# A change to a kernel

A Trainium2 kernel in raw Bass. Each change is traced through the code before it is run; then its result is given, and at the end why.

## The inputs

From the reference program:

~~~python
D_MODEL = 1024
BATCH = 1
SEQ = 512
DEPTH = 2
GRID_W = 64
Q_BLOCK = 128
NORM_EPS = 1e-6
ROPE_THETA = 10000.0
HY_D = 256
HY_ORDER = 2
HY_EMB = 33
HY_BANDS = (HY_EMB - 1) // 2
HY_FILTER_HIDDEN = 64
HY_DECAY_TARGET = 1e-2
HY_FAST_DECAY_PCT = 0.3
HY_SLOW_DECAY_PCT = 1.5
GQA_HEADS = 8
GQA_KV_HEADS = 2
GQA_HEAD_DIM = 64
MLA_HEADS = 4
MLA_Q_RANK = 256
MLA_KV_RANK = 128
MLA_NOPE_DIM = 64
MLA_ROPE_DIM = 32
MLA_V_DIM = 64
D_MIX = HY_D + GQA_HEADS * GQA_HEAD_DIM + MLA_HEADS * MLA_V_DIM
D_FF = 2816
IN_SPLITS = ((HY_ORDER + 1) * HY_D, GQA_HEADS * GQA_HEAD_DIM, GQA_KV_HEADS * GQA_HEAD_DIM,
             GQA_KV_HEADS * GQA_HEAD_DIM, MLA_Q_RANK, MLA_KV_RANK, MLA_ROPE_DIM)
D_IN = 1952
kernel_name = 'hybrid_hyena_gqa_mla_encoder'
F32 = jnp.float32
~~~

The reference program's inputs, by name, type and shape:

~~~text
x: float32 [1, 512, 1024]
mix_pre_norm: float32 [2, 1024]
w_in: float32 [2, 1024, 1952]
hy_conv_w: float32 [2, 3, 768]
hy_conv_b: float32 [2, 768]
hy_filt_w1: float32 [2, 33, 64]
hy_filt_b1: float32 [2, 64]
hy_filt_freq1: float32 [2, 64]
hy_filt_w2: float32 [2, 64, 64]
hy_filt_b2: float32 [2, 64]
hy_filt_freq2: float32 [2, 64]
hy_filt_w3: float32 [2, 64, 1024]
hy_skip: float32 [2, 2, 256]
gqa_q_norm: float32 [2, 64]
gqa_k_norm: float32 [2, 64]
mla_q_a_norm: float32 [2, 256]
mla_w_uq: float32 [2, 256, 384]
mla_kv_a_norm: float32 [2, 128]
mla_w_ukv: float32 [2, 128, 512]
hy_out_norm: float32 [2, 256]
gqa_out_norm: float32 [2, 512]
mla_out_norm: float32 [2, 256]
w_out: float32 [2, 1024, 1024]
mix_post_norm: float32 [2, 1024]
ffn_pre_norm: float32 [2, 1024]
w_up: float32 [2, 1024, 5632]
ffn_conv_w: float32 [2, 3, 5632]
ffn_conv_b: float32 [2, 5632]
w_down: float32 [2, 2816, 1024]
ffn_post_norm: float32 [2, 1024]
~~~

## The kernel

This version passes the check below. Parts that the changes do not touch are left out, as marked.

~~~python
from contextlib import ExitStack
import concourse.bass as bass
import numpy as np
from concourse import mybir
F32 = mybir.dt.float32
F32R = mybir.dt.float32r
ACT = mybir.ActivationFunctionType
ALU = mybir.AluOpType
AX = mybir.AxisListType
P = 128
DM, T, DEPTH = 1024, 512, 2
DC = DM // P
TC = T // P
GRID_W = 64
EPS = 1e-6
HD, HEMB, HHID = 256, 33, 64
GH, GKV, GD = 8, 2, 64
MH, MQR, MKVR, MN, MR, MV = 4, 256, 128, 64, 32, 64
MD = MN + MR
DFF = 2816
FC = DFF // P
D_IN = 3 * HD + GH * GD + 2 * GKV * GD + MQR + MKVR + MR
NF = T // 2
WIN = -(-D_IN // P)
# ... lines 25 to 30 left out
assert C_MKR == WIN - 1 and D_IN - C_MKR * P == MR
ITEM = 8
I_OUT = WIN
I_UP = I_OUT + DC
# ... lines 35 to 40 stand in the diff
for _name, _n in (("mix_pre", DC), ("hy_w", 18), ("hy_b", 6), ("skip", 4), ("mqa", 2), ("mkva", 1),
                  ("g_out", DC), ("mix_post", DC), ("ffn_pre", DC), ("ffn_post", DC), ("gq", 1), ("gk", 1)):
# ... lines 43 to 47 left out
PML = 3 * P
# ... lines 49 to 51 left out
class Chain:
    def __init__(self, eng, sem):
        self.eng, self.sem, self.n = eng, sem, 0
    def do(self, ins):
        ins.then_inc(self.sem, 1)
        self.n += 1
# ... lines 58 to 62 left out
def build(nc, a, out):
    ctx = ExitStack()
    with ctx:
        def sb(name, shape, dt=F32, scope=ctx):
            return scope.enter_context(nc.sbuf_tensor(name, shape, dt))
        def sem(name):
            return ctx.enter_context(nc.semaphore(name))
        xT = sb("xT", [P, DC, T])
        raw = sb("raw", [P, 2, ITEM * P])
        wh = sb("wh", [P, 2, ITEM * P], F32R)
        wl = sb("wl", [P, 2, ITEM * P], F32R)
        ident = sb("ident", [P, P])
# ... lines 75 to 77 left out
        perm_m = sb("perm_m", [MD, MD])
        rope = sb("rope", [P, 4, T])
        rbc = sb("rbc", [P, T])
        std = sb("std", [P, T])
        rr = sb("rr", [P, 2, T])
        sq = sb("sq", [P, 2, T])
        acc = sb("acc", [P, T])
        yt = sb("yt", [P, 2, T])
        pad = sb("pad", [P, 2, T + 2])
# ... lines 87 to 94 stand in the diff
        with ExitStack() as s:
            gh = sb("gh", [P, DC, T], F32R, s)
            gl = sb("gl", [P, DC, T], F32R, s)
        prob = sb("prob", [P, 2, TC, T])
# ... lines 99 to 104 stand in the diff
            fprod = sb("fprod", [P, T], F32, s)
        with ExitStack() as s:
            xio = sb("xio", [P, TC, DM], F32, s)
# ... lines 108 to 118 stand in the diff
        kb = sb("kb", [P, GKV, T], F32R)
        vg = sb("vg", [P, TC, 3 * GD])
        cq = sb("cq", [P, 2, T])
        ckv = sb("ckv", [P, T])
        kr = sb("kr", [P, T])
        with ExitStack() as s:
# ... lines 125 to 140 left out
        with ExitStack() as s:
            with ExitStack() as s2:
                q2 = sb("q2", [P, 2, T], F32R, s2)
                ckh = sb("ckh", [P, T], F32R, s2)
                ckl = sb("ckl", [P, T], F32R, s2)
                cqh = sb("cqh", [P, 2, T], F32R, s2)
                cql = sb("cql", [P, 2, T], F32R, s2)
                uqr = sb("uqr", [P, 2, MH * MD], F32, s2)
                uqh = sb("uqh", [P, 2, MH * MD], F32R, s2)
                uql = sb("uql", [P, 2, MH * MD], F32R, s2)
                ukr = sb("ukr", [P, T], F32, s2)
                ukh = sb("ukh", [P, T], F32R, s2)
                ukl = sb("ukl", [P, T], F32R, s2)
# ... lines 154 to 156 left out
            mv = sb("mv", [P, TC, 2, 3 * MV], F32, s)
            probT1 = sb("probT1", [P, TC, T], F32, s)
# ... lines 159 to 165 stand in the diff
                     "evac", "conv1", "conv_done", "nsq", "nstat", "nstd", "nrm", "nperm", "roped", "vtr", "vcopy",
                     "khi", "klo",
                     "f_mm", "f_arg", "f_sin", "fc_mm", "fc_done", "fd_mm", "fd_copy", "fd_done",
                     "ha_mm", "hu_copy", "he_mm", "ho_mm", "he_copy", "h_prod", "hc_mm", "h_done",
                     "q2hi", "q2lo", "s_tile", "nmax", "p_ready", "pt_tile", "pt_act", "pt_dve", "pv", "y_head",
                     "mhi", "mlo", "kr_copy", "b7_full", "b7_free",
# ... lines 172 to 179 left out
        def one(w, lay):
            return w[bass.ds(lay, 1)]
        GROUPS = [(uc, 0, 2, 0), (qf, 0, 4, 2), (cq, 0, 2, 6)]
# ... lines 183 to 186 left out
        assert len(B7) == 2 * GH
        HEADS = GH + MH
        @block.sync
# ... lines 190 to 195 stand in the diff
            x_quarter(0)
# ... lines 197 to 207 stand in the diff
                    (PM["hy_b"], 0, a["hy_conv_b"]), (PM["skip"], 0, a["hy_skip"].rearrange("l k n -> l (k n)")),
# ... lines 209 to 214 left out
            for row, tile, v in rows:
                sp.dma_start(stage[row:row + v.shape[1] // P, tile, :, :],
                             v.rearrange("l (k p) -> k l p", p=P)).then_inc(S["par_in"], 16)
            for n, m in (("gqa_q_norm", "gq"), ("gqa_k_norm", "gk")):
# ... lines 219 to 246 stand in the diff
                sp.dma_start(TF[:], a["c_tf"]).then_inc(S["tab_in"], 16)
                sp.dma_start(TI[:], a["c_ti"]).then_inc(S["tab_in"], 16)
                with sp.Fori(4, WIN - 3, 2) as i:
                    for j in range(2):
                        item(lay, i + j, w_in[bass.ds(lay, 1), :, :, bass.ds((i + j) * P, P)])
# ... lines 252 to 271 left out
                for i in range(2):
                    item(lay, ITEMS + i, w_in[DEPTH - 1:DEPTH, :, :, i * P:(i + 1) * P])
            res = out.rearrange("b (c p) d -> p (b c) d", p=P)
            for c in range(TC):
                sp.wait_ge(S["o_copy"], 2 * c + 2)
                sp.dma_start(res[:, c, :], xio[:, c, :]).then_inc(S["out_sem"], 16)
# ... lines 278 to 291 stand in the diff
                                        ALU.subtract).then_inc(S["lo_ready"], 1)
# ... lines 293 to 299 stand in the diff
            pool.sem_inc(S["x_new"], DC)
            with pool.Fori(0, DEPTH) as lay:
                with pool.Fori(2, I_OUT - 1, 2) as n:
                    for slot in range(2):
                        lo(lay * ITEMS + n + slot, slot)
# ... lines 305 to 331 left out
        def _(act):
            A = nc.scalar.activation
            def hi(lay, n, slot):
                g = lay * ITEMS + n
                act.wait_ge(S[f"raw{slot}"], lay * (8 * ITEMS) + n * 8 + (16 - 8 * slot))
                act.wait_ge(S["pe_item"], g + 1)
                A(wh[:, slot, :], raw[:, slot, :], ACT.Copy).then_inc(S["hi_ready"], 1)
# ... lines 339 to 346 left out
            def tables(name):
                nc.scalar.preload_act_table_set(name)
            def prep(q, off):
                for c in range(DC):
# ... lines 351 to 354 left out
                    A(sq[:, c % 2, :], xT[:, c, :], ACT.Square).then_inc(S["xsq"], 1)
                act.wait_ge(S["xsq_used"], q * DC + DC)
                inverse_root(rbc[:], std[:], ps[:, 1, :], DM).then_inc(S["rbc_ready"], 1)
            def ysquare(lay, b, m):
# ... lines 359 to 361 left out
                A(sq[:, m % 2, :], ps[:, m, :], ACT.Square).then_inc(S["ysq"], 1)
                if m < 2:
                    A(yt[:, m, :], ps[:, m, :], ACT.Copy).then_inc(S["ycopy"], 1)
# ... lines 365 to 390 stand in the diff
                col = lay * PML
                def par(name, i=0):
                    return pm[:, bass.ds(col + (PM[name] + i), 1)]
                def conv1(i):
                    act.wait_ge(S["evac"], lay * WIN + i + 1)
                    A(uc[:, i, :], pad[:, i % 2, 1:T + 1], ACT.Identity, scale=par("hy_w", 6 + i),
                      bias=par("hy_b", i)).then_inc(S["conv1"], 1)
                nsq_n = [0]
                def squares(i, src):
                    act.wait_ge(S["evac"], lay * WIN + i + 1)
# ... lines 401 to 426 left out
                def u_copy(o):
                    act.wait_ge(S["ha_mm"], lay * 2 + o + 1)
                    A(ut[:].rearrange("p (b c) d -> p b (c d)", b=2), ps[:, 4:6, :], ACT.Copy).then_inc(S["hu_copy"], 1)
# ... lines 430 to 433 left out
                for t in range(WIN + 2):
# ... lines 435 to 456 left out
                    if t == 5:
# ... lines 458 to 466 stand in the diff
                    if t == C_K + 4:
                        act.wait_ge(S["h_prod"], lay * 2 + 2)
                        act.wait_ge(S["mla_in"], lay * 32 + 32)
                        q_hi(0)
                        q_hi(1)
                        for dst, src in ((uqh, uqr), (ukh, ukr)):
                            A(dst[:], src[:], ACT.Copy).then_inc(S["mhi"], 1)
                    if t == WIN:
                        act.wait_ge(S["h_done"], lay * 2 + 2)
                        act.wait_ge(S["nrm"], lay * 7 + 6)
                        A(cqh[:], cq[:], ACT.Copy).then_inc(S["mhi"], 1)
                    if t == WIN + 1:
                        act.wait_ge(S["nrm"], lay * 7 + 7)
                        A(ckh[:], ckv[:], ACT.Copy).then_inc(S["mhi"], 1)
                gsq_n = [0]
                def group_squares(g):
                    src, c0, n, _ = GROUPS[g]
                    for c in range(n):
                        k = gsq_n[0]
                        gsq_n[0] += 1
                        if k >= 2:
                            act.wait_ge(S["gsq_used"], lay * DC + k - 1)
# ... lines 489 to 494 stand in the diff
                    act.wait_ge(S["gstd"], lay * 3 + g + 1)
                def group_hi(g):
                    src, _, n, c0 = GROUPS[g]
                    for c in range(n):
                        act.wait_ge(S["y_norm"], lay * DC + c0 + c + 1)
                        A(yh[:, c0 + c, :], src[:, c, :], ACT.Copy).then_inc(S["ygh"], 1)
                def kr_copies():
                    act.wait_ge(S["roped"], lay * 6 + 6)
                    for hh in range(MH):
                        A(mkf[MN:MD, hh, :], kr[MN:MD, :], ACT.Copy).then_inc(S["kr_copy"], 1)
# ... lines 505 to 517 left out
                def denominators(h):
# ... lines 519 to 524 left out
                    inverse_root(rr[o_rows, h % 2, :], std[o_rows, :], ps[d_rows, 6, :], 1,
                                 bias=False).then_inc(S["head_inv"], 1)
                exps(0)
                for h in range(HEADS):
# ... lines 529 to 534 left out
                        denominators(h - 1)
# ... lines 536 to 551 stand in the diff
                group_squares(2)
                group_root(2)
                group_hi(2)
                for m in range(DC):
                    act.wait_ge(S["pe_item"], lay * ITEMS + I_OUT + m + 3)
# ... lines 557 to 562 left out
                with act.Fori(0, FC) as j:
                    r = lay * FC + j
                    def tap(k):
                        act.wait_ge(S["f_evac"], r * 2 + k + 3)
                        A(cv[:, k, :], pad[:, k, 1:T + 1], ACT.Identity,
                          scale=pm[:, bass.ds(col + j + (PM["ffn_w1"] + k * FC), 1)],
                          bias=pm[:, bass.ds(col + j + (PM["ffn_b"] + k * FC), 1)]).then_inc(S["f_conv1"], 1)
# ... lines 570 to 578 left out
                for m in range(DC):
# ... lines 580 to 582 left out
                    act.wait_ge(S["pe_item"], lay * ITEMS + I_DOWN + 3 * m + 2 + 3)
# ... lines 584 to 587 left out
            for c in range(TC):
                for b in range(2):
                    k = 2 * c + b
                    act.wait_ge(S["o_tr"], k + 1)
                    A(xio[:, c, b * T:(b + 1) * T], ps[:, 4 + k % 4, :], ACT.Copy).then_inc(S["o_copy"], 1)
# ... lines 593 to 604 stand in the diff
                    pe.wait_ge(S[f"x_in{c // 2}"], 16)
                if c >= 4:
                    pe.wait_ge(S["x_first"], c - 3)
                for t in range(TC):
# ... lines 609 to 620 stand in the diff
                if i >= 2:
# ... lines 622 to 629 stand in the diff
            def stat_post(lay, b):
                pe.wait_ge(S["ysq_used"], (lay * 2 + b) * DC + DC)
                pe.wait_ge(S["ycopy"], (lay * 2 + b) * 2 + 2)
                mm(ps[:, 0, :], ones[:], acc[:], start=True, stop=True).then_inc(S["stat_post"], 1)
            def tiles(lay, n, slot, bank, tile_n, rh, rl, k0, start, stop, cols=P, gate=None, ks=None):
                g = lay * ITEMS + n
                pe.wait_ge(S["hi_ready"], g + 1)
                pe.wait_ge(S["lo_ready"], g + 3)
# ... lines 638 to 648 left out
            with pe.Fori(0, DEPTH) as lay:
                def item(t):
                    if t >= 2:
                        pe.wait_ge(S["evac"], lay * WIN + t - 1)
                    cols = min(P, D_IN - t * P)
                    def gate(k):
                        if t == 0:
                            square_sum(lay * 2, k)
                            pe.wait_ge(S["gh_ready"], lay * 2 * DC + k + 1)
                            pe.wait_ge(S["gl_ready"], lay * 2 * DC + k + 1)
                    if t == 1:
                        pe.wait_ge(S["rbc_ready"], lay * 2 + 1)
                    tiles(lay, t, t % 2, t % 2, DC, gh, gl, 0, True, True, cols, gate)
# ... lines 662 to 673 stand in the diff
                        ins = mm(ps[:, b + d, :].rearrange("p (o n) -> p o n", o=2), h2[:, lo:lo + 2 * P - 1:2], w[:, d, :, :],
                                 start=True, stop=True)
                    ins.then_inc(S["fc_mm"], 1)
                def filt_spec(k):
                    b = 4 + 2 * (k % 2)
                    if k == 0:
                        pe.wait_ge(S["tab_in"], lay * 32 + 32)
# ... lines 681 to 683 left out
                    src = hsum if k < 2 else hdif
# ... lines 685 to 689 left out
                def h_turn(o):
                    if o == 0:
                        pe.wait_ge(S["fd_done"], lay * 4 + 4)
                        pe.wait_ge(S["conv_done"], lay * 6 + 2)
                    else:
                        pe.wait_ge(S["h_done"], lay * 2 + 1)
                    for j in range(4):
                        par_, c = divmod(j, 2)
                        for cc in range(2):
                            t0 = 2 * P * c + par_
                            at = (j % 2) * HD + cc * P
                            ins = nc.tensor.transpose(ps[:, 4 + j // 2, at:at + P], uc[:, cc, t0:t0 + 2 * P - 1:2], ident[:])
                    ins.then_inc(S["ha_mm"], 1)
# ... lines 703 to 711 left out
                def h_inverse(o):
                    pe.wait_ge(S["h_prod"], lay * 2 + o + 1)
                    for cc in range(2):
                        for par_ in range(2):
                            spec = fa if par_ == 0 else fb
                            for k in range(4):
                                ri, fc = divmod(k, 2)
                                lo = fc * HD + cc * P
                                ins = mm(ps[:, 6 + cc, par_ * NF:(par_ + 1) * NF], spec[:, ri, lo:lo + P],
                                         TI[:, par_, k, :], start=(k == 0), stop=(k == 3))
                    ins.then_inc(S["hc_mm"], 1)
# ... lines 723 to 729 left out
                def permute(k, src):
# ... lines 731 to 733 left out
                    mm(ps[:, 3, :], perm_g[:], src, start=True, stop=True).then_inc(S["nperm"], 1)
                item(0)
                for t in range(1, WIN + 2):
# ... lines 737 to 742 left out
                    if t == 5:
# ... lines 744 to 756 stand in the diff
                    if C_Q <= t - 1 <= C_K:
# ... lines 758 to 762 left out
                    if t == C_V + 2:
                        pe.wait_ge(S["evac"], lay * WIN + C_V + 1)
                        pe.wait_ge(S["roped"], lay * 6 + 5)
# ... lines 766 to 771 left out
                        stat(6, [1], ones, 7)
# ... lines 773 to 779 stand in the diff
                        pe.wait_ge(S["gstd"], lay * 3 + g)
                    else:
                        pe.wait_ge(S["b7_free"], lay * len(B7) + len(B7))
                    pe.wait_ge(S["gsq_used"], lay * DC + GROUPS[g][3] + n)
                    mm(ps[:, 7, :], ones[:], acc[:], start=True, stop=True).then_inc(S["gstat"], 1)
                def scores(h):
                    for qc in range(TC):
                        cols = slice(qc * P, (qc + 1) * P)
                        if h == 0:
                            if qc == 0:
                                pe.wait_ge(S["evac"], lay * WIN + WIN)
# ... lines 791 to 797 stand in the diff
                            if qc == 0:
# ... lines 799 to 806 left out
                        else:
# ... lines 808 to 810 left out
                            mm(ps[:, qc, :], mqf[0:MD, h - GH, cols], mkf[0:MD, h - GH, :], start=True, stop=True) \
                                .then_inc(S["s_tile"], 1)
                def bank7(k):
                    kind, i = B7[k]
# ... lines 815 to 821 stand in the diff
                        n, last = 0, 5
                        for c in range(2):
                            for w, x in ((uqh, cqh), (uqh, cql), (uql, cqh)):
                                ins = mm(ps[0:MD, 7, :], w[:, c, i * MD:(i + 1) * MD], x[:, c, :], start=(n == 0), stop=(n == last))
# ... lines 826 to 831 left out
                    else:
                        cols = slice(i * P, (i + 1) * P)
# ... lines 834 to 846 left out
                def values(h):
# ... lines 848 to 853 left out
                    pe.wait_ge(S["pt_act"], (lay * HEADS + h) * 2 + 2)
                    pe.wait_ge(S["pt_dve"], (lay * HEADS + h) * 2 + 2)
                    for sc in range(TC):
# ... lines 857 to 861 left out
                        ins = mm(ps[:, 6, :], v, probT[h % 2][:, sc, :], start=(sc == 0), stop=(sc == TC - 1))
# ... lines 863 to 870 stand in the diff
                        bank7(2 * h)
                    turn(h, (0, 1))
                    if h:
                        values(h - 1)
# ... lines 875 to 880 stand in the diff
                    pe.wait_ge(S["ygl"], lay * DC + k + 1)
                pe.wait_ge(S["p_ready"], (lay * HEADS + HEADS) * 4)
                ready = GROUPS[2][3]
                for m in range(2):
                    tiles(lay, I_OUT + m, m, m, DC, yh, yl, 0, True, True, gate=gate_out, ks=range(ready))
# ... lines 886 to 889 left out
                pe.wait_ge(S["y_head"], lay * HEADS + HEADS)
# ... lines 891 to 931 left out
        def _(dve):
            V = Chain(dve, dve_self)
            tt, ts, stt = nc.vector.tensor_tensor, nc.vector.tensor_scalar, nc.vector.scalar_tensor_tensor
            copy = nc.vector.tensor_copy
            def operand_lo(q, off, c):
                dve.wait_ge(S["gh_ready"], q * DC + c + 1)
                stt(out=gl[:, c, :], in0=xT[:, c, :], scalar=pm[:, bass.ds(off + c, 1)], in1=gh[:, c, :].bitcast(F32),
                    op0=ALU.mult, op1=ALU.subtract).then_inc(S["gl_ready"], 1)
            def ysum(lay, b, m):
                k = (lay * 2 + b) * DC + m
                dve.wait_ge(S["ysq"], k + 1)
                if m == 0:
                    copy(acc[:], sq[:, 0, :]).then_inc(S["ysq_used"], 1)
                else:
                    dve.wait_ge(S["ysq_used"], k)
# ... lines 947 to 962 stand in the diff
                V.do(ts(n, n, -MAGIC, None, ALU.add))
                V.join()
                for part in PI2:
                    V.do(stt(out=x, in0=n, scalar=-part, in1=x, op0=ALU.mult, op1=ALU.add))
# ... lines 967 to 988 stand in the diff
                    dve.wait_ge(S["pe_item"], lay * ITEMS + t + 3)
                    if 2 <= t < C_Q:
                        dve.wait_ge(S["conv_done"], lay * 6 + t - 1)
                    tt(dst, ps[0:rows, t % 2, :], rbc[0:rows, :], ALU.mult).then_inc(S["evac"], 1)
# ... lines 993 to 1029 left out
                def h_first(o):
                    dve.wait_ge(S["he_copy"], lay * 2 + o + 1)
                    dve.wait_ge(S["ho_mm"], lay * 2 + o + 1)
                    V.do(tt(fa[:], ebuf[:], ps[:, 4:6, :], ALU.add))
                    V.do(tt(fb[:], ebuf[:], ps[:, 4:6, :], ALU.subtract))
                    V.join()
                    times(fa, KP, o, ya)
                def h_second(o):
                    times(fb, KM, o, ebuf)
                    V.do(tt(fa[:], ya[:], ebuf[:], ALU.add))
                    tt(fb[:], ya[:], ebuf[:], ALU.subtract).then_inc(S["h_prod"], 1)
                    V.join()
                def h_gate(o):
                    dve.wait_ge(S["hc_mm"], lay * 2 + o + 1)
                    dve.wait_ge(S["conv_done"], lay * 6 + 4 + 2 * o)
                    for cc in range(2):
                        u = uc[:, cc, :].rearrange("p (n two) -> p two n", two=2)
                        y = ps[:, 6 + cc, :].rearrange("p (two n) -> p two n", two=2)
                        V.do(stt(out=u, in0=u, scalar=par("skip", 2 * o + cc), in1=y, op0=ALU.mult, op1=ALU.add))
                    V.join()
                    V.do(tt(uc[:, 0, :], uc[:, 0, :], uc[:, 2 + 2 * o, :], ALU.mult))
                    V.join()
                    tt(uc[:, 1, :], uc[:, 1, :], uc[:, 3 + 2 * o, :], ALU.mult).then_inc(S["h_done"], 1)
                    dve.wait_ge(S["h_done"], lay * 2 + o + 1)
# ... lines 1054 to 1063 left out
                def rotate(k, x, rows, table, bank=3):
                    dve.wait_ge(S["nperm"], lay * 6 + k + 1)
                    V.do(tt(yt[rows, 0, :], x, rope[rows, table, :], ALU.mult))
                    V.do(tt(yt[rows, 1, :], ps[rows, bank, :], rope[rows, table + 1, :], ALU.mult))
                    V.join()
                    tt(x, yt[rows, 0, :], yt[rows, 1, :], ALU.add).then_inc(S["roped"], 1)
                def klo():
                    for kv in range(GKV):
                        rows = slice(kv * GD, (kv + 1) * GD)
                        for half in range(2):
# ... lines 1074 to 1079 stand in the diff
                dve.wait_ge(S["rbc_ready"], lay * 2 + 1)
                for t in range(WIN + 2):
                    if t == 0:
                        evac(0, pad[:, 0, 1:T + 1])
# ... lines 1084 to 1108 left out
                    if t == C_V + 2:
# ... lines 1110 to 1112 left out
                        copy(vg[:, :, 2 * GD:3 * GD], v[:, :, GD:2 * GD]).then_inc(S["vcopy"], 1)
# ... lines 1114 to 1118 left out
                        spectrum(2 * (t - 2) + 1)
                    if t == 6:
# ... lines 1121 to 1141 stand in the diff
                        k = gsq_n[0]
                        gsq_n[0] += 1
                        dve.wait_ge(S["gsq"], lay * DC + k + 1)
                        if c == 0:
                            if g:
                                dve.wait_ge(S["gstat"], lay * 3 + g)
                            copy(acc[:], sq[:, k % 2, :]).then_inc(S["gsq_used"], 1)
                        else:
                            dve.wait_ge(S["gsq_used"], lay * DC + k)
                            tt(acc[:], acc[:], sq[:, k % 2, :], ALU.add).then_inc(S["gsq_used"], 1)
                def group_norm(g):
                    src, _, n, c0 = GROUPS[g]
                    dve.wait_ge(S["gstd"], lay * 3 + g + 1)
                    for c in range(n):
                        stt(out=src[:, c, :], in0=src[:, c, :], scalar=par("g_out", c0 + c), in1=rbc[:], op0=ALU.mult,
                            op1=ALU.mult).then_inc(S["y_norm"], 1)
                def group_lo(g):
                    src, _, n, c0 = GROUPS[g]
                    for c in range(n):
# ... lines 1161 to 1169 stand in the diff
                        dve.wait_ge(S["s_tile"], (lay * HEADS + h) * 4 + qc + 1)
                        V.do(nc.vector.reduce_max(nm[:, h % 2, qc:qc + 1], ps[:, qc, :], AX.X))
                    V.join()
                    ts(ns[:, h % 2, :], nm[:, h % 2, :], -scale, None, ALU.mult).then_inc(S["nmax"], 1)
                def pt_copy(h, sc):
                    dve.wait_ge(S["pt_tile"], (lay * HEADS + h) * 4 + sc + 1)
                    if h >= 2 and sc == 1:
                        dve.wait_ge(S["pv"], lay * HEADS + h - 1)
                    copy(probT[h % 2][:, sc, :], ps[:, 5, :]).then_inc(S["pt_dve"], 1)
# ... lines 1179 to 1195 left out
                def head_out(h):
# ... lines 1197 to 1199 left out
                    dst = qf[rows, h // 2, :] if h < GH else cq[rows, (h - GH) // 2, :]
# ... lines 1201 to 1203 left out
                    tt(dst, ps[o_rows, 6, :], rr[o_rows, h % 2, :], ALU.mult).then_inc(S["y_head"], 1)
                maxima(0)
                for h in range(HEADS):
# ... lines 1207 to 1212 left out
                        head_out(h - 1)
# ... lines 1214 to 1229 stand in the diff
                group_sum(2)
                group_norm(2)
                group_lo(2)
# ... lines 1233 to 1277 left out
def constants():
# ... lines 1279 to 1289 left out
    rows, cols = np.divmod(np.arange(T), GRID_W)
# ... lines 1291 to 1301 left out
    for i in range(2):
        at = MN + i * MR // 2
# ... lines 1304 to 1312 left out
    lo, hi = np.log(1e-2) / 1.5, np.log(1e-2) / 0.3
# ... lines 1314 to 1316 left out
    tiles = lambda x: x.reshape(2, P, 2, HD).transpose(1, 2, 0, 3).reshape(P, 4, HD)
# ... lines 1318 to 1345 left out
~~~

## The check

Each version is built for the chip and then run in the instruction-level simulator with its race detector on. The run must end, and the outputs must be finite and agree with the reference within bounds. A version can fail by a data race, a semaphore race, a deadlock, NaN or inf, wrong values, a read of memory that it has not written, or a refusal by the build. The simulator fills memory that was never written with NaN and refuses most reads of bytes that still belong to an earlier tile.

## Change 1, to the kernel above

~~~diff
--- before.py
+++ after.py
@@ -35,6 +35,7 @@
 I_DOWN = I_UP + 2 * FC
 DOWN_PARTS = [(k, min(ITEM, FC - k)) for k in range(0, FC, ITEM)]
 ITEMS = I_DOWN + DC * len(DOWN_PARTS)
+assert DEPTH == 2 and DEPTH * HHID == P
 assert I_OUT % 2 == 0 and I_UP % 2 == 0 and I_DOWN % 2 == 0 and ITEMS % 2 == 0
 PM = {}
 _at = 0
@@ -87,8 +88,7 @@
         cv = sb("cv", [P, 2, T])
         pm = sb("pm", [P, DEPTH * PML])
         h2 = sb("h2", [P, T + 4])
-        w3 = sb("w3", [P, 4 * HD])
-        hs = sb("hs", [HHID, DEPTH, T])
+        w3 = sb("w3", [P, DEPTH, 4 * HD])
         eps = sb("eps", [P, 1])
         nm = sb("nm", [P, 2, TC])
         ns = sb("ns", [P, 2, TC])
@@ -99,6 +99,8 @@
         probT0 = sb("probT0", [P, TC, T])
         mqf = sb("mqf", [P, MH, T])
         with ExitStack() as s:
+            tb = sb("tb", [P, DC, T], F32, s)
+        with ExitStack() as s:
             fh = sb("fh", [P, FC, T], F32R, s)
             fl = sb("fl", [P, FC, T], F32R, s)
             gact = sb("gact", [P, T], F32, s)
@@ -108,11 +110,11 @@
             pstage = sb("pstage", [P, 3 * DEPTH, P], F32, s)
             zT = sb("zT", [HEMB, T], F32, s)
             fw1 = sb("fw1", [HEMB, DEPTH, HHID], F32, s)
-            fw2 = sb("fw2", [HHID, DEPTH, HHID], F32, s)
-            fst = sb("fst", [4 * DEPTH, HHID], F32, s)
-            fbf = sb("fbf", [HHID, 4 * DEPTH], F32, s)
-            h1 = sb("h1", [HHID, DEPTH, T], F32, s)
-            arg = sb("arg", [HHID, DEPTH + 1, T], F32, s)
+            fw2 = sb("fw2", [P, P], F32, s)
+            fst = sb("fst", [4, P], F32, s)
+            fbf = sb("fbf", [P, 4], F32, s)
+            h1 = sb("h1", [P, T], F32, s)
+            arg = sb("arg", [P, 2, T], F32, s)
         uc = sb("uc", [P, 6, T])
         qf = sb("qf", [P, GH // 2, T])
         ka = sb("ka", [P, GKV, T], F32R)
@@ -159,7 +161,7 @@
         probT = [probT0, probT1]
         ps = ctx.enter_context(nc.psum_tensor("ps", [P, 8, T], F32))
         S = {}
-        for name in ("ident_in", "fconst_in", "const_in", "x_in0", "x_in1", "x_in2", "x_in3", "par_in", "h2_ok", "fst_tr", "filt_in", "tab_in", "mla_in", "raw0", "raw1", "out_sem",
+        for name in ("ident_in", "fconst_in", "const_in", "x_in0", "x_in1", "x_in2", "x_in3", "par_in", "fst_tr", "raw_ok", "fw2_in", "w3_in", "filt_in", "tab_in", "mla_in", "raw0", "raw1", "out_sem",
                      "hi_ready", "lo_ready", "pe_item", "x_tr", "x_first", "par_tr", "par_ok", "const_ok",
                      "gh_ready", "gl_ready", "xsq", "xsq_used", "rbc_ready", "t_ready", "act_self", "act_marks", "head_inv",
                      "ysq", "ysq_used", "ycopy", "stat_post", "rms_post", "x_new",
@@ -190,6 +192,17 @@
         def _(sp):
             tok = a["x"].rearrange("b (c p) d -> p (b c) d", p=P)
             sp.dma_start(ident[:], a["c_ident"]).then_inc(S["ident_in"], 16)
+            w_in = a["w_in"].rearrange("l (c p) n -> l p c n", p=P)
+            w_out = a["w_out"].rearrange("l (c p) n -> l p c n", p=P)
+            w_up = a["w_up"].rearrange("l (c p) n -> l p c n", p=P)
+            w_down = a["w_down"].rearrange("l (c p) n -> l p c n", p=P)
+            def item(lay, n, src, tiles=ITEM, cols=P):
+                slot = item.slot
+                item.slot = 1 - slot
+                sp.wait_ge(S["lo_ready"], lay * ITEMS + n + 1)
+                dst = raw[:, slot, :].rearrange("p (c n) -> p c n", n=P)[:, 0:tiles, 0:cols]
+                sp.dma_start(dst, src.rearrange("o p c n -> (o p) c n")).then_inc(S[f"raw{slot}"], 16)
+            item.slot = 0
             def x_quarter(i):
                 cols = slice(i * DM // 4, (i + 1) * DM // 4)
                 sp.dma_start(xio[:, :, cols], tok[:, :, cols]).then_inc(S[f"x_in{i}"], 16)
@@ -197,11 +210,15 @@
             sp.dma_start(zT[:], a["c_z"]).then_inc(S["fconst_in"], 16)
             sp.dma_start(fw1[:], a["hy_filt_w1"].rearrange("l k n -> k l n")).then_inc(S["fconst_in"], 16)
             for i, n in enumerate(("hy_filt_b1", "hy_filt_freq1", "hy_filt_b2", "hy_filt_freq2")):
-                sp.dma_start(fst[i * DEPTH:(i + 1) * DEPTH, :], a[n]).then_inc(S["fconst_in"], 16)
+                sp.dma_start(fst[i:i + 1, :], a[n].rearrange("(o l) n -> o (l n)", o=1)).then_inc(S["fconst_in"], 16)
             x_quarter(1)
-            sp.dma_start(fw2[:], a["hy_filt_w2"].rearrange("l k n -> k l n")).then_inc(S["fconst_in"], 16)
             x_quarter(2)
+            item(0, 0, w_in[0:1, :, :, 0:P])
             x_quarter(3)
+            sp.wait_ge(S["const_ok"], 1)
+            for l in range(DEPTH):
+                at = slice(l * HHID, (l + 1) * HHID)
+                sp.dma_start(fw2[at, at], a["hy_filt_w2"][l]).then_inc(S["fw2_in"], 16)
             stage = pstage[:].rearrange("p (l t) n -> p t l n", t=3)
             g0 = PM["g_out"]
             rows = [(PM["mix_pre"], 0, a["mix_pre_norm"]), (PM["hy_w"], 0, a["hy_conv_w"].rearrange("l k n -> l (k n)")),
@@ -219,28 +236,17 @@
                 for half in range(2):
                     sp.dma_start(stage[PM[m]:PM[m] + 1, 0, :, half * GD:(half + 1) * GD],
                                  a[n].rearrange("(o l) n -> o l n", o=1)).then_inc(S["par_in"], 16)
-            w_in = a["w_in"].rearrange("l (c p) n -> l p c n", p=P)
-            w_out = a["w_out"].rearrange("l (c p) n -> l p c n", p=P)
-            w_up = a["w_up"].rearrange("l (c p) n -> l p c n", p=P)
-            w_down = a["w_down"].rearrange("l (c p) n -> l p c n", p=P)
-            def item(lay, n, src, tiles=ITEM, cols=P):
-                slot = item.slot
-                item.slot = 1 - slot
-                sp.wait_ge(S["lo_ready"], lay * ITEMS + n + 1)
-                dst = raw[:, slot, :].rearrange("p (c n) -> p c n", n=P)[:, 0:tiles, 0:cols]
-                sp.dma_start(dst, src.rearrange("o p c n -> (o p) c n")).then_inc(S[f"raw{slot}"], 16)
-            item.slot = 0
-            for i in range(2):
-                item(0, i, w_in[0:1, :, :, i * P:(i + 1) * P])
+            item(0, 1, w_in[0:1, :, :, P:2 * P])
+            for l in range(DEPTH):
+                for lo in range(0, 4 * HD, T):
+                    sp.dma_start(w3[l * HHID:(l + 1) * HHID, l, lo:lo + T], a["hy_filt_w3"][l][:, lo:lo + T]
+                                 ).then_inc(S["w3_in"], 16)
             for dst, src in ((b64, "c_b64"), (perm_g, "c_perm_g"), (perm_m, "c_perm_m"), (rope, "c_rope")):
                 sp.dma_start(dst[:], a[src]).then_inc(S["const_in"], 16)
             sp.wait_ge(S["par_ok"], 3 * DEPTH)
-            sp.wait_ge(S["f_sin"], 2 * DEPTH)
+            sp.wait_ge(S["f_sin"], 2)
             with sp.Fori(0, DEPTH) as lay:
                 sp.wait_ge(S["x_new"], lay * 2 * DC + DC)
-                for lo in range(0, 4 * HD, T):
-                    sp.dma_start(w3[0:HHID, lo:lo + T], one(a["hy_filt_w3"], lay).rearrange("o k n -> (o k) n")[:, lo:lo + T]
-                                 ).then_inc(S["filt_in"], 16)
                 sp.dma_start(win[:], a["c_win"]).then_inc(S["filt_in"], 16)
                 for i in range(2, 4):
                     item(lay, i, w_in[bass.ds(lay, 1), :, :, i * P:(i + 1) * P])
@@ -278,14 +284,15 @@
             sp.wait_ge(S["out_sem"], 16 * TC)
         @block.gpsimd
         def _(pool):
+            nc.gpsimd.memset(raw[:], 0.0).then_inc(S["raw_ok"], 1)
+            pool.wait_ge(S["raw_ok"], 1)
+            pool.sem_inc(S["lo_ready"], 2)
             nc.gpsimd.memset(ones[:], 1.0)
             nc.gpsimd.memset(eps[:], EPS)
             nc.gpsimd.memset(h2[:], 0.0)
+            nc.gpsimd.memset(fw2[:], 0.0)
             nc.gpsimd.memset(w3[:], 0.0)
-            nc.gpsimd.memset(pad[:], 0.0)
-            nc.gpsimd.memset(raw[:], 0.0).then_inc(S["const_ok"], 1)
-            pool.wait_ge(S["const_ok"], 1)
-            pool.sem_inc(S["lo_ready"], 2)
+            nc.gpsimd.memset(pad[:], 0.0).then_inc(S["const_ok"], 1)
             def lo(g, slot):
                 pool.wait_ge(S["hi_ready"], g + 1)
                 nc.gpsimd.tensor_tensor(wl[:, slot, :], raw[:, slot, :], wh[:, slot, :].bitcast(F32),
@@ -293,7 +300,7 @@
             def add(lay, b):
                 for c in range(DC):
                     pool.wait_ge(S["t_ready"], (lay * 2 + b) * DC + c + 1)
-                    nc.gpsimd.tensor_tensor(xT[:, c, :], xT[:, c, :], cv[:, c % 2, :], ALU.add).then_inc(S["x_new"], 1)
+                    nc.gpsimd.tensor_tensor(xT[:, c, :], xT[:, c, :], tb[:, c, :], ALU.add).then_inc(S["x_new"], 1)
             lo(0, 0)
             lo(1, 1)
             pool.wait_ge(S["x_first"], DC)
@@ -365,26 +372,26 @@
             def post(lay, b):
                 act.wait_ge(S["stat_post"], lay * 2 + b + 1)
                 inverse_root(rr[:, 0, :], std[:], ps[:, 0, :], DM).then_inc(S["rms_post"], 1)
-            def sines(i):
-                k, l = divmod(i, DEPTH)
-                act.wait_ge(S["f_arg"], i + 1)
-                A((h1 if k == 0 else hs)[:, l, :], arg[:, l, :], ACT.Sin).then_inc(S["f_sin"], 1)
+            def sines(k):
+                act.wait_ge(S["f_arg"], k + 1)
+                A(h1[:] if k == 0 else h2[:, 1:T + 1], arg[:, 0, :], ACT.Sin).then_inc(S["f_sin"], 1)
             for c in range(DC):
                 act.wait_ge(S["x_tr"], c + 1)
                 A(xT[:, c, :], ps[:, c % 4, :], ACT.Copy).then_inc(S["x_first"], 1)
-                if c in (1, 2):
-                    sines(c - 1)
+                if c == 1:
+                    sines(0)
+            act.wait_ge(S["const_ok"], 1)
+            sines(1)
+            act.wait_ge(S["pe_item"], 2)
+            tables("natural_log_exp_and_others")
+            hi(0, 0, 0)
             for i in range(3 * DEPTH):
                 act.wait_ge(S["par_tr"], i + 1)
                 n = PM_ROWS[i % 3]
                 A(pm[:, i * P:i * P + n], ps[:, 4 + i % 2, 0:n], ACT.Copy).then_inc(S["par_ok"], 1)
-                if i < DEPTH:
-                    sines(DEPTH + i)
             act.wait_ge(S["x_first"], DC)
             act.wait_ge(S["par_ok"], 3 * DEPTH)
             act.wait_ge(S["const_ok"], 1)
-            tables("natural_log_exp_and_others")
-            hi(0, 0, 0)
             hi(0, 1, 1)
             with act.Fori(0, DEPTH) as lay:
                 C.restart()
@@ -458,9 +465,9 @@
                         u_copy(0)
                     if t == 6:
                         e_copy(0)
+                    if t == 9:
+                        u_copy(1)
                     if t == 10:
-                        u_copy(1)
-                    if t == 11:
                         e_copy(1)
                     if t == C_K + 3:
                         khi()
@@ -489,6 +496,7 @@
                         A(sq[:, k % 2, :], src[:, c, :], ACT.Square).then_inc(S["gsq"], 1)
                 def group_root(g):
                     act.wait_ge(S["gstat"], lay * 3 + g + 1)
+                    act.wait_ge(S["head_inv"], lay * HEADS + (GH, GH + 1, HEADS)[g])
                     if g:
                         act.wait_ge(S["y_norm"], lay * DC + GROUPS[g][3])
                     inverse_root(rbc[:], std[:], ps[:, 7, :], GROUPS[g][2] * P).then_inc(S["gstd"], 1)
@@ -536,16 +544,16 @@
                     pt_copy(h, 2)
                     if h == 1:
                         kr_copies()
+                    if h == GH - 1:
+                        group_squares(0)
                     if h == GH:
-                        group_squares(0)
-                    if h == GH + 1:
+                        group_root(0)
                         act.wait_ge(S["y_head"], lay * HEADS + GH)
                         group_squares(1)
-                        group_root(0)
-                    if h == GH + 2:
+                    if h == GH + 1:
                         group_root(1)
                         group_hi(0)
-                    if h == GH + 3:
+                    if h == GH + 2:
                         group_hi(1)
                 denominators(HEADS - 1)
                 act.wait_ge(S["y_head"], lay * HEADS + HEADS)
@@ -593,12 +601,10 @@
         @block.tensor
         def _(pe):
             mm = nc.tensor.matmul
-            def filt_layer(i):
-                k, l = divmod(i, DEPTH)
-                if k:
-                    pe.wait_ge(S["f_sin"], i - DEPTH + 1)
-                w, x = (fw1[:, l, :], zT[:]) if k == 0 else (fw2[:, l, :], h1[:, l, :])
-                mm(ps[0:HHID, 6 + l, :], w, x, start=True, stop=True).then_inc(S["f_mm"], 1)
+            def filt_layer(k):
+                w, x = (fw1[:].rearrange("k l n -> k (l n)"), zT[:]) if k == 0 else (fw2[:], h1[:])
+                mm(ps[:, 6, :], w, x, start=True, stop=True).then_inc(S["f_mm"], 1)
+            pe.sem_inc(S["pe_item"], 2)
             pe.wait_ge(S["ident_in"], 16)
             for c in range(DC):
                 if c % 2 == 0:
@@ -609,12 +615,12 @@
                     ins = nc.tensor.transpose(ps[:, c % 4, t * P:(t + 1) * P], xio[:, t, c * P:(c + 1) * P], ident[:])
                 ins.then_inc(S["x_tr"], 1)
                 if c == 1:
-                    pe.wait_ge(S["fconst_in"], 16 * 7)
-                    nc.tensor.transpose(ps[0:HHID, 5, 0:4 * DEPTH], fst[:], ident[0:4 * DEPTH, 0:4 * DEPTH])                         .then_inc(S["fst_tr"], 1)
-                    for i in range(DEPTH):
-                        filt_layer(i)
-            for i in range(DEPTH, 2 * DEPTH):
-                filt_layer(i)
+                    pe.wait_ge(S["fconst_in"], 16 * 6)
+                    nc.tensor.transpose(ps[:, 5, 0:4], fst[:], ident[0:4, 0:4]).then_inc(S["fst_tr"], 1)
+                    filt_layer(0)
+            pe.wait_ge(S["fw2_in"], 16 * DEPTH)
+            pe.wait_ge(S["f_sin"], 1)
+            filt_layer(1)
             pe.wait_ge(S["par_in"], 16 * 20)
             for i in range(3 * DEPTH):
                 n = PM_ROWS[i % 3]
@@ -622,8 +628,9 @@
                     pe.wait_ge(S["par_ok"], i - 1)
                 nc.tensor.transpose(ps[:, 4 + i % 2, 0:n], pstage[0:n, i, :], ident[0:n, 0:n]).then_inc(S["par_tr"], 1)
             pe.wait_ge(S["const_in"], 16 * 4)
+            pe.wait_ge(S["w3_in"], 16 * 2 * DEPTH)
+            pe.wait_ge(S["f_sin"], 2)
             pe.wait_ge(S["const_ok"], 1)
-            pe.sem_inc(S["pe_item"], 2)
             def square_sum(q, k):
                 pe.wait_ge(S["xsq"], q * DC + k + 1)
                 mm(ps[:, 1, :], ones[:], sq[:, k % 2, :], start=(k == 0), stop=(k == DC - 1)).then_inc(S["xsq_used"], 1)
@@ -662,12 +669,11 @@
                 def filt_taps(j):
                     par_, c = divmod(j, 2)
                     if j == 0:
-                        pe.wait_ge(S["h2_ok"], lay + 1)
-                        pe.wait_ge(S["filt_in"], lay * 48 + 48)
+                        pe.wait_ge(S["filt_in"], lay * 16 + 16)
                     if j >= 2:
                         pe.wait_ge(S["fc_done"], lay * 4 + j - 1)
                     b = 4 + 2 * (j % 2)
-                    w = w3[:].rearrange("k (o d n) -> k d o n", o=2, d=2)
+                    w = w3[:, bass.ds(lay, 1), :].rearrange("k l (o d n) -> k d (l o) n", o=2, d=2)
                     t0 = 2 * P * c + par_
                     for d in range(2):
                         lo = t0 + 1 - d
@@ -744,13 +750,13 @@
                         h_turn(0)
                     if t == 6:
                         h_forward(0)
+                    if t == 8:
+                        h_inverse(0)
                     if t == 9:
-                        h_inverse(0)
+                        h_turn(1)
                     if t == 10:
-                        h_turn(1)
-                    if t == 11:
                         h_forward(1)
-                    if t == 14:
+                    if t == 13:
                         h_inverse(1)
                     if t < WIN:
                         item(t)
@@ -773,7 +779,8 @@
                     if t == WIN:
                         pe.wait_ge(S["evac"], lay * WIN + WIN)
                         pe.wait_ge(S["vcopy"], lay + 1)
-                        mm(ps[0:MD, 3, :], perm_m[:], kr[0:MD, :], start=True, stop=True).then_inc(S["nperm"], 1)
+                        pe.wait_ge(S["h_done"], lay * 2 + 2)
+                        mm(ps[0:MD, 7, :], perm_m[:], kr[0:MD, :], start=True, stop=True).then_inc(S["nperm"], 1)
                 def group(g):
                     n = GROUPS[g][2]
                     if g:
@@ -791,7 +798,7 @@
                             if qc == 2:
                                 pe.wait_ge(S["nstd"], lay * 7 + 7)
                             if qc == 3:
-                                pe.wait_ge(S["roped"], lay * 6 + 6)
+                                pe.wait_ge(S["vcopy"], lay + 1)
                         else:
                             pe.wait_ge(S["p_ready"], (lay * HEADS + h - 1) * 4 + qc + 1)
                         if h < GH:
@@ -815,7 +822,7 @@
                     if k:
                         pe.wait_ge(S["b7_free"], lay * len(B7) + k)
                     else:
-                        pe.wait_ge(S["h_done"], lay * 2 + 2)
+                        pe.wait_ge(S["roped"], lay * 6 + 6)
                         pe.wait_ge(S["mhi"], lay * 4 + 4)
                         pe.wait_ge(S["mlo"], lay * 4 + 4)
                     if kind == "q":
@@ -863,8 +870,6 @@
                     ins.then_inc(S["pv"], 1)
                 scores(0)
                 for h in range(HEADS):
-                    if h in (GH + 1, GH + 2):
-                        group(h - GH - 1)
                     if h + 1 < HEADS:
                         scores(h + 1)
                     if h < GH:
@@ -875,6 +880,8 @@
                     turn(h, (2, 3))
                     if h < GH:
                         bank7(2 * h + 1)
+                    if h in (GH, GH + 1):
+                        group(h - GH)
                 values(HEADS - 1)
                 def gate_out(k):
                     pe.wait_ge(S["ygh"], lay * DC + k + 1)
@@ -947,16 +954,12 @@
                     tt(acc[:], acc[:], sq[:, m % 2, :], ALU.add).then_inc(S["ysq_used"], 1)
             def step(lay, b, gain, c):
                 y = yt[:, c, :] if c < 2 else ps[:, c, :]
-                if c >= 2:
-                    dve.wait_ge(S["x_new"], (lay * 2 + b + 1) * DC + c - 1)
-                stt(out=cv[:, c % 2, :], in0=y, scalar=pm[:, bass.ds(lay * PML + (gain + c), 1)], in1=rr[:, 0, :],
+                stt(out=tb[:, c, :], in0=y, scalar=pm[:, bass.ds(lay * PML + (gain + c), 1)], in1=rr[:, 0, :],
                     op0=ALU.mult, op1=ALU.mult).then_inc(S["t_ready"], 1)
-            def sine_arg(i):
-                k, l = divmod(i, DEPTH)
-                dve.wait_ge(S["f_mm"], i + 1)
-                bias = lambda n, l: fbf[:, n * DEPTH + l:n * DEPTH + l + 1]
-                x, n = arg[:, l, :], arg[:, DEPTH, :]
-                V.do(ts(x, ps[0:HHID, 6 + l, :], bias(2 * k, l), bias(2 * k + 1, l), ALU.add, ALU.mult))
+            def sine_arg(k):
+                dve.wait_ge(S["f_mm"], k + 1)
+                x, n = arg[:, 0, :], arg[:, 1, :]
+                V.do(ts(x, ps[:, 6, :], fbf[:, 2 * k:2 * k + 1], fbf[:, 2 * k + 1:2 * k + 2], ALU.add, ALU.mult))
                 V.join()
                 V.do(ts(n, x, 1.0 / (2 * np.pi), MAGIC, ALU.mult, ALU.add))
                 V.join()
@@ -967,22 +970,21 @@
                     V.join()
                 ts(x, x, PI, -PI, ALU.min, ALU.max).then_inc(S["f_arg"], 1)
             dve.wait_ge(S["fst_tr"], 1)
-            V.do(copy(fbf[:], ps[0:HHID, 5, 0:4 * DEPTH]))
+            V.do(copy(fbf[:], ps[:, 5, 0:4]))
             V.join()
-            for i in range(2 * DEPTH):
-                sine_arg(i)
+            for k in range(2):
+                sine_arg(k)
             dve.wait_ge(S["x_first"], DC)
             dve.wait_ge(S["par_ok"], 3 * DEPTH)
             dve.wait_ge(S["const_ok"], 1)
             dve.wait_ge(S["const_in"], 16 * 4)
-            dve.wait_ge(S["f_sin"], 2 * DEPTH)
+            dve.wait_ge(S["f_sin"], 2)
             dve.sem_inc(S["f_evac"], 2)
             with dve.Fori(0, DEPTH) as lay:
                 V.restart()
                 col = lay * PML
                 def par(name, i=0, rows=slice(0, P)):
                     return pm[rows, bass.ds(col + (PM[name] + i), 1)]
-                copy(h2[0:HHID, 1:T + 1], hs[:, bass.ds(lay, 1), :].rearrange("k o n -> k (o n)")).then_inc(S["h2_ok"], 1)
                 V.do(nc.vector.memset(kr[0:MN, :], 0.0))
                 V.do(nc.vector.memset(vg[:, :, GD:2 * GD], 1.0))
                 def evac(t, dst, rows=P):
@@ -1074,6 +1076,10 @@
                             dve.wait_ge(S["khi"], lay * 4 + 2 * kv + 2)
                             tt(kb[half * GD:(half + 1) * GD, kv, :], cv[rows, 0, :], ka[rows, kv, :].bitcast(F32),
                                ALU.subtract).then_inc(S["klo"], 1)
+                def mla_lo(k):
+                    dst, src, hi_ = ((uql, uqr, uqh), (ukl, ukr, ukh), (cql, cq, cqh), (ckl, ckv, ckh))[k]
+                    dve.wait_ge(S["mhi"], lay * 4 + k + 1)
+                    tt(dst[:], src[:], hi_[:].bitcast(F32), ALU.subtract).then_inc(S["mlo"], 1)
                 everything = slice(0, P)
                 for c in range(DC):
                     operand_lo(lay * 2, col + PM["mix_pre"], c)
@@ -1121,21 +1127,27 @@
                         h_first(0)
                     if t == 7:
                         h_second(0)
-                    if t == 8:
                         h_gate(0)
+                    if t == 10:
+                        h_first(1)
                     if t == 11:
-                        h_first(1)
+                        h_second(1)
                     if t == 12:
-                        h_second(1)
+                        h_gate(1)
                     if t == 13:
                         klo()
-                        h_gate(1)
+                    if t == 14:
+                        mla_lo(0)
+                        mla_lo(1)
                     if t == C_MQ + 2:
                         norm(5, [(cq[:, 0, :], par("mqa", 0)), (cq[:, 1, :], par("mqa", 1))])
                     if t == C_MKV + 1:
                         norm(6, [(ckv[:], par("mkva"))])
                     if t == WIN:
-                        rotate(5, kr[MN:MD, :], slice(MN, MD), 2)
+                        mla_lo(2)
+                    if t == WIN + 1:
+                        mla_lo(3)
+                        rotate(5, kr[MN:MD, :], slice(MN, MD), 2, bank=7)
                 gsq_n = [0]
                 def group_sum(g):
                     for c in range(GROUPS[g][2]):
@@ -1161,9 +1173,6 @@
                         dve.wait_ge(S["ygh"], lay * DC + c0 + c + 1)
                         tt(yl[:, c0 + c, :], src[:, c, :], yh[:, c0 + c, :].bitcast(F32), ALU.subtract).then_inc(S["ygl"], 1)
                 V.do(nc.vector.memset(mv[:, :, :, MV:2 * MV], 1.0))
-                for k, (dst, src, hi_) in enumerate(((uql, uqr, uqh), (ukl, ukr, ukh), (cql, cq, cqh), (ckl, ckv, ckh))):
-                    dve.wait_ge(S["mhi"], lay * 4 + k + 1)
-                    tt(dst[:], src[:], hi_[:].bitcast(F32), ALU.subtract).then_inc(S["mlo"], 1)
                 def maxima(h):
                     scale = GD ** -0.5 if h < GH else MD ** -0.5
                     for qc in range(TC):
@@ -1214,16 +1223,17 @@
                     pt_copy(h, 3)
                     if h < GH:
                         bank7(2 * h + 1)
+                    if h == GH - 1:
+                        group_sum(0)
                     if h == GH:
-                        group_sum(0)
+                        group_sum(1)
                     if h == GH + 1:
-                        group_sum(1)
+                        group_norm(0)
                     if h == GH + 2:
                         dve.wait_ge(S["y_head"], lay * HEADS + GH)
-                        group_norm(0)
                         group_norm(1)
+                        group_lo(0)
                     if h == GH + 3:
-                        group_lo(0)
                         group_lo(1)
                 head_out(HEADS - 1)
                 dve.wait_ge(S["y_head"], lay * HEADS + HEADS)
~~~

### Trace

1. Hunks in diff order.
   - New assert: DEPTH == 2 and 2*64 == 128.
   - w3 becomes [P,2,1024] and hs goes.
   - New tb [P,8,512] sits in a closed scope after mqf.
   - fw2, fst, fbf, h1 and arg become 128-wide with both layers stacked.
   - Semaphores: h2_ok goes; raw_ok, fw2_in and w3_in come.
   - SP issues item 0 early, fills the fw2 and w3 blocks after const_ok, and filt_in drops to 16 per layer.
   - Pool clears raw first, then the rest, and add reads tb.
   - ACT: two sines, with hi(0) early. PE: two filter layers in bank 6.
   - Hyena steps move earlier by one or more t.
   - The kr permutation moves from bank 3 to bank 7.
   - The mla lo copies move into the t loop.
   - The group sums, roots and norms move to earlier heads.

2. Space. w3 grows by 4 KiB per partition and hs releases 4 KiB. tb is 16 KiB in a closed scope of its own, over the same bytes as fh and fl at 44 KiB each, so the peak does not rise.

3. Filter layer 0. fw1 viewed as [33,128] with zT [33,512] gives [128,512] in bank 6, which is legal. fst has four rows of 128: b1, f1, b2, f2. Its transpose gives ps[:,5,0:4], and `fbf[:, 2*k:2*k+1]` with the next column gives bias then freq. DMAs on fconst_in: zT, fw1 and four rows, so 96 = `16 * 6`.

4. Filter layer 1. Is fw2 fully written? Pool memsets it, SP waits const_ok before the two diagonal DMAs, and PE waits `fw2_in` 32, so the off-diagonal zeros are ordered through SP. Bank 6 is rewritten only after f_sin 1, which follows f_arg 1 and thus the DVE read. arg[:,0] is rewritten only after f_mm 2, which follows that same sine.

5. h2 and w3. sines(1) writes h2[:,1:513] after `act.wait_ge(S["const_ok"], 1)`. The w3 DMAs come after SP's const_ok wait, four of them = 64 = `16 * 2 * DEPTH`. For layer lay the other layer's 64 rows of w3[:,lay] are zero, so contracting over 128 partitions gives only the right layer. In the view "(l o)", l has stride 1024 = 2*512, so the merge is regular. The rhs is 2*256 = 512 columns, one bank.

6. const_ok now rides the pad memset, last on Pool. Do the earlier memsets precede it? Each Q7 core works through its own partitions in order, and completion needs all eight, so the last one's completion covers ones, eps, h2, fw2 and w3. raw has its own raw_ok before lo_ready is raised.

7. Startup deadlock. SP item(0,0) needs lo_ready 1, given by Pool unconditionally. ACT: copies 0 and 1, sines(0) (needs PE's c==1 work and DVE), copies 2..7, sines(1) (needs fw2_in, f_sin 1). Then hi(0,0,0) needs raw0 16 and pe_item 1, and PE raised pe_item by 2 first. PE's par transposes then meet ACT's par copies. Item slots run 0 then 1, as before. No cycle.

8. tb against its neighbours. tb covers uc (12 KiB) and qf[:,0:2], and also fh[:,0:8] and xio.
   - Mix post: step runs after rms_post, behind stat_post, behind every out matmul, which waited for ygh and ygl. The uc and qf readers are finished.
   - FFN: fh is first written after up matmuls that need gh of all eight chunks, so all Pool adds have read tb.
   - Down: fh readers precede stat_post.
   - Next layer: uc is written after evac, which needs rbc over all chunks.
   - Output: xio[:,0,0:512] is tb[:,0], whose add is needed by the first transpose; the next half needs chunks 4..7, so later writes follow every add. The output's PE wait is left out, but its data need this.

9. Dropped wait `x_new` in step: each c has its own tb slice, so no reuse exists inside one pass. The second pass starts after DVE has seen gh_ready built on the first pass's x_new.

10. Hyena order, o=0. DVE t=7: h_second(0) raises h_prod 1, then h_gate(0) waits hc_mm 1. PE produces that at t=8 before item(8). To get there PE needs item(7) (evac 6) and the stat of tile 6 (evac 7), both done by DVE by t=6. conv_done 4 has been met by the reuse waits in evac up to t=5. PE t=9 h_turn(1) needs h_done 1.

11. o=1. PE turn 9, ACT u_copy 9, PE forward 10, ACT e_copy 10, DVE h_first 10: the same offsets as o=0 at 5, 5, 6, 6, 6. h_second is at 11, h_gate(1) at 12 waits for PE t=13. PE at t=12 may permute the k tile, which needs its norm. The norm's line is left out; a stat at t=11 points to a DVE norm by then. Banks 6 and 7 are rewritten by forward(1) only after h_done 1 through h_turn(1).

12. mla_lo. At t=14 DVE waits mhi 1 and 2, from ACT t=14, which waits h_prod 2 and mla_in. The SP line that issues those loads is left out; ACT stood at the same wait before. Targets that share space with spectra or TI are written after h_gate(1), hence after hc_mm 2. mla_lo(2) at 16 pairs with ACT at 16 (nrm 6, DVE t=14). mla_lo(3) at 17 pairs with nrm 7 (DVE t=15).

13. Bank 7 for kr. Does stat(6, [1], ones, 7) use bank 7? scores(0) holds qc == 2 for nstd 7, so that stat is in bank 2, and 7 fits the eighth square's index. The gate reads of bank 7 end by `h_done` 2, which PE waits on. bank7(0) waits roped 6, after DVE read the permutation. Bank 3 in scores now needs vcopy, its last reader.

14. Groups. squares(0) and sum(0) fall at h=7. PE group(0), end of h=8, waits b7_free 16 and gsq_used 2. ACT group_root(0) at h=8 needs head_inv 8, supplied by denominators(7) in that iteration. Then y_head 8 comes from DVE's head_out(7), before its group_sum(1), which waits gstat 1 for acc. PE group(1), end of h=9, needs gstd 1 and gsq_used 6. root(1) needs head_inv 9 and y_norm 2 from group_norm(0) at h=9. group_norm(1) at h=10 waits gstd 2, and group_hi(1) on ACT follows it. No wait points to a later step of its own chain. std, shared with denominators, is guarded both ways by head_inv and the gstd wait.

15. yh and yl may lie over q2 and the MLA operands. hi(0) at h=9 comes after gstat 2, hence after scores(7) and all of bank7, so those readers are done.

16. filt_in counts 16 per layer and the only printed waiter agrees; a hidden waiter at 48 would hang, but none is visible. Weighing: no fault was found. The riskiest new access is tb over uc, fh and xio, closed by the stat_post/rms_post chain and the x_new chain. The remaining doubt is in left-out waits around the shifted hyena steps. The forecast is a pass.

Verdict before the run: it passes the check (chance of passing: 83 in 100).

### Result

The version passed the check.

## Why change 1 passed

A near version failed with a data race:

~~~text
RaceCondition: Single-core race (core 0)
WRITE(std) without proper synchronization with prior op READ(std) which is Activation instruction #183, but this WRITE is only synchronized with Activation instructions through #182.
Prior Instruction I-1341 : ACT Activation wait:S[act_self]>=16 out=[dt.float32@rr_set+66048:[[1024, 64], [1, 512]]] in=[dt.float32@std_set+32768:[[512, 64], [1, 512]], 0, -1, 0] func=ActivationFunctionType.Exp  update:S[head_inv]++1
[cut]
~~~

From that version to this one:

~~~diff
--- before.py
+++ after.py
@@ -497,4 +497,5 @@
                 def group_root(g):
                     act.wait_ge(S["gstat"], lay * 3 + g + 1)
+                    act.wait_ge(S["head_inv"], lay * HEADS + (GH, GH + 1, HEADS)[g])
                     if g:
                         act.wait_ge(S["y_norm"], lay * DC + GROUPS[g][3])
~~~

In the loop over heads, ACT's `std` row buffer has two users. `denominators` fills it and reads it with an Exp that raises `head_inv`; `group_root` writes it again through `inverse_root(rbc[:], std[:], ...)`. The change moves `group_root(0)` to h == GH, the iteration that also runs head 7's denominators, and ahead of the `y_head` wait for GH. Its `gstat` wait says nothing about that Exp: the sum comes from `group_squares(0)` at h == GH - 1.

The added `act.wait_ge(S["head_inv"], lay * HEADS + (GH, GH + 1, HEADS)[g])` orders them. The three values are 8, 9 and 12, the counts after heads 7, 8 and 11.

The near version lacks only this line. Its message names the `std` read of an Exp that writes `rr` at 66048 = 64*1024 + 512, so rows from 64 and slot 1, an odd head, and raises `head_inv`. The message does not name the writer, but the line that removes the fault stands in `group_root`, and only `group_root(0)` follows an odd head's Exp with no `y_head` wait between, so the pair is head 7's Exp and the first write of `group_root(0)`. For g = 2 the `y_head` wait for HEADS stands in between.

The rule comes from the message: ACT is known complete only through #182, and the read is #183, so issue order on one engine is not taken as completion. In the old kernel `group_root(0)` followed the `y_head` wait for GH, which likely covered head 7; head 8 was likely covered by the `gsq_used` waits in `group_squares(1)`, whose squares are issued after head 8's denominators.

On a chip. No chip run of this version is shown, and a pass in the simulator leaves that open.

The trace in hindsight. The forecast was right. Step 14 decided it: "guarded both ways by head_inv and the gstd wait", with head_inv 8 matched to denominators(7) and head_inv 9 listed for root(1). It gave the `std` race one clause and did not show why `gstat` alone is too weak; step 16 ranked `tb` as the riskiest access instead. Steps 8, 11, 12, 13 and 15 rest partly on left-out lines: the output wait, the k norm, the MLA loads, bank 3's reader and the yh and yl layout. The pass settles those doubts for the simulator, and the hidden `filt_in` waiter of step 16 too.

To carry over. When a step that writes a shared scratch buffer such as `std` is moved next to another user on the same engine, check that a wait or an explicit drain on that engine, ahead of the write, covers the other user's last read. A wait on the step's own input does not do so unless the work it waits for had itself waited for that read or for a compute instruction issued after it on the same engine.
